# A change to a kernel

A Trainium2 kernel in raw Bass. Each change is traced through the code before it is run; then its result is given, and at the end why.

## The inputs

From the reference program:

~~~python
D_MODEL = 1024
BATCH = 1
SEQ = 512
DEPTH = 2
N_MIXERS = 4
HEAD_DIM = 64
ROPE_THETA = 500000.0
ROT_DIM = HEAD_DIM // 4
Q_BLOCK = 128
A_HEADS = 16
A_KV_HEADS = 4
A_WINDOW = 128
B_HEADS = 16
B_Q_RANK = 384
B_KV_RANK = 256
B_NOPE = 64
B_ROPE = 32
B_V = 64
C_HEADS = 16
C_KV_HEADS = 4
C_CMP_LEN = 32
C_CMP_STRIDE = 16
C_CMP_HIDDEN = 128
C_SEL_LEN = 64
C_N_SEL = 16
C_WINDOW = 512
D_HEADS = 8
D_SUB = 64
M_GROUPS = 4
M_PER_GROUP = 8
M_EXPERTS = M_GROUPS * M_PER_GROUP
M_TOPK = 2
M_HIDDEN = 512
LN_EPS = 1e-5
RMS_EPS = 1e-6
D_MIX = D_MODEL
N_GROUPS = 4
GROUP_WIDTH = D_MIX // N_GROUPS
N_HEADS_GROUP = GROUP_WIDTH // HEAD_DIM
CONF_KERNEL = 31
SHORT_KERNEL = 3
FFN_KERNEL = 3
D_FF = 2816
BLOCK_Q = 128
RET_CHUNK = 128
ROPE_BASE = 10000.0
NORM_EPS = 1e-6
N_IN_SLICES = 12
D_IN = N_IN_SLICES * GROUP_WIDTH
_drawn_inputs = setup_inputs
def setup_inputs(seed=0):
    out = dict(first_inputs(seed))
    for name, value in second_inputs(seed + 1).items():
        if name != "x":
            out[name + "_2"] = value
    return out
def setup_inputs(seed=0):
    import zlib
    import numpy as np
    out = dict(_drawn_inputs(seed))
    spreads = {}
    factors = {'b_q_norm': 7.01, 'b_kv_norm': 3.987, 'conf_dw_b_2': 2.848, 'conf_ln_b_2': 5.999}
    for name, (base, spread) in spreads.items():
        noise = np.random.default_rng([zlib.crc32(name.encode()), seed]).standard_normal(out[name].shape)
        drawn = base * np.exp(spread * noise) if base else spread * noise
        out[name] = jnp.asarray(drawn.astype(out[name].dtype))
    for name, factor in factors.items():
        out[name] = (out[name] * factor).astype(out[name].dtype)
    return out
~~~

## The kernel

This version passes the check below. Parts that the changes do not touch are left out, as marked.

~~~python
import math
from contextlib import ExitStack
import numpy as np
import concourse.bass as bass
from concourse import mybir
F32, BF16, I32, U32 = mybir.dt.float32, mybir.dt.bfloat16, mybir.dt.int32, mybir.dt.uint32
F32R = mybir.dt.float32r
ALU = mybir.AluOpType
ACT = mybir.ActivationFunctionType
AX = mybir.AxisListType
P = 128
SEQ = 512
D = 1024
NT = SEQ // P
ND = D // P
HD = 64
NEG = -1.0e30
DEPTH = 2
# ... lines 19 to 21 left out
B_HEADS, B_QR, B_KVR, B_NOPE, B_ROPE, B_V = 16, 384, 256, 64, 32, 64
GROUPS, PER_GROUP, TOPK, HIDDEN = 4, 8, 2, 512
EXPERTS = GROUPS * PER_GROUP
# ... lines 25 to 50 left out
C_END = C_MASKS + P
# ... lines 52 to 62 left out
    for st in starts:
# ... lines 64 to 94 left out
class Stage:
    def __init__(self, nc, name):
        self.nc, self.name, self.ctx, self.sem_ctx, self.sems = nc, name, ExitStack(), ExitStack(), []
# ... lines 98 to 105 left out
class Link:
    def __init__(self, eng, sem):
        self.eng, self.sem, self.n = eng, sem, 0
# ... lines 109 to 117 left out
class Core:
    def __init__(self, nc, a, out):
        self.nc, self.a, self.out, self.stale = nc, a, out, []
        self.resid = nc.alloc_sbuf_tensor("resid", [P, NT, D], F32)
        self.cst = nc.alloc_sbuf_tensor("cst", [P, C_END], F32)
        self.identb = nc.alloc_sbuf_tensor("identb", [P, P], BF16)
        self.maskab = nc.alloc_sbuf_tensor("maskab", [P, 2 * P], BF16)
# ... lines 125 to 131 stand in the diff
        for st in self.stale:
            for s in st.sems:
                eng.sem_clear(s)
    @property
    def early(self):
        return self.hT[:, :, :].rearrange("p (n a) s -> p n (a s)", n=2)
    def free_stale(self):
# ... lines 139 to 147 stand in the diff
    def ident(self):
        return self.const(C_ID)
def rope_tile(k, dve, link, raw, rot, tables, tmp, rotated):
# ... lines 151 to 153 left out
class Split:
    def __init__(self, st, name, shape):
        self.hi, self.lo = st.sb(name + "_hi", shape, F32R), st.sb(name + "_lo", shape, F32R)
# ... lines 157 to 160 left out
class Plan:
    def __init__(self, k, name, at):
        self.nc, self.name, self.at = k.nc, name, at
    def put(self, name, kb, shape, dt=F32):
        end = int(kb * 1024) + math.prod(shape[1:]) * (2 if dt == BF16 else 4)
        assert int(kb * 1024) % 32 == 0 and self.at + end <= self.nc.sbuf_usable_end, (name, self.at + end)
        return self.nc.alloc_sbuf_tensor_at(f"{self.name}_{name}", shape, dt, offset=self.at + int(kb * 1024))
    def split(self, name, hi_kb, lo_kb, shape):
        return self.put(name + "_hi", hi_kb, shape, F32R), self.put(name + "_lo", lo_kb, shape, F32R)
    def row(self, kb, tensors):
        out, at = [], int(kb * 1024)
# ... lines 172 to 175 left out
class Routing:
    def __init__(self, st, plan, hT, in_blk_kb, in_slot_kb, le_kb, xs_kb, first_kb, then_kb):
        self.hT = hT
# ... lines 179 to 184 left out
        self.ys = plan.put("ys", le_kb - 2, [P, 2, 512], F32R)
        self.sel, self.iota = plan.put("sel", first_kb, [P, SEQ], F32R), plan.put("iota", first_kb + 2, [P, SEQ])
# ... lines 187 to 342 left out
class AfterMix:
    def __init__(self, st, plan, name, gain_kb, small_kb):
        self.gain, self.shift = plan.put(name + "gain", gain_kb, [P, D]), plan.put(name + "shift", gain_kb + 4, [P, D])
        self.gains_at = 32
        self.stats, self.mv, self.lnv, self.rs, self.eps = plan.row(small_kb, [
            (name + n, shape, F32) for n, shape in (("stats", [P, NT, 2, 6]), ("mv", [P, NT, 2]), ("lnv", [P, NT]), ("rs", [P, NT]), ("eps", [P, 1]))])
        (self.gain_in, self.out_made, self.evacuated, self.counted, self.var_ready, self.logged, self.rooted, self.gained, self.normed) = (
            st.sem(name + n) for n in ("gain_in", "out_made", "evacuated", "counted", "var_ready", "logged", "rooted", "gained", "normed_x"))
# ... lines 351 to 353 left out
    def add(self, k, dve, t, half, bank):
        n = 2 * t + half
        part = k.resid[:, t, half * 512:(half + 1) * 512]
        dve.wait_ge(self.out_made, n + 1)
        dve.scalar_tensor_tensor(part, part, ALPHA, k.ps[:, bank, :], ALU.mult, ALU.add).then_inc(self.evacuated, 1)
        dve.wait_ge(self.evacuated, n + 1)
        dve.bn_stats(self.stats[:, t, half, :], part).then_inc(self.counted, 1)
# ... lines 361 to 371 stand in the diff
        act.wait_ge(self.logged, t + 1)
        act.activation(self.rs[:, t:t + 1], self.lnv[:, t:t + 1], ACT.Exp, scale=-0.5).then_inc(self.rooted, 1)
    def norm(self, k, dve, t):
        self.centre(k, dve, t)
        self.finish(k, dve, t)
    def centre(self, k, dve, t):
        if t == 0:
            dve.wait_ge(self.gain_in, self.gains_at)
        dve.wait_ge(self.var_ready, t + 1)
        dve.scalar_tensor_tensor(k.resid[:, t, :], k.resid[:, t, :], self.mv[:, t, 0:1], self.gain[:, :], ALU.subtract, ALU.mult).then_inc(self.gained, 1)
    def finish(self, k, dve, t):
        x = k.resid[:, t, :]
        dve.wait_ge(self.rooted, t + 1)
        dve.wait_ge(self.gained, t + 1)
        dve.scalar_tensor_tensor(x, x, self.rs[:, t:t + 1], self.shift[:, :], ALU.mult, ALU.add).then_inc(self.normed, 1)
    def turn(self, k, pe, rt, t):
        pe.wait_ge(self.normed, t + 1)
        if t:
            pe.wait_ge(rt.taken[0], t)
            pe.wait_ge(rt.taken[1], t)
        for j in range(ND):
            ins = pe.transpose(k.ps[:, 4 + j // 4, (j % 4) * P:(j % 4 + 1) * P], k.resid[:, t, j * P:(j + 1) * P], k.ident)
# ... lines 394 to 414 stand in the diff
WIN_UNITS = [(0, 0, 0), (1, 0, 0), (0, 0, 1), (1, 0, 1), (0, 1, 0), (1, 1, 0), (0, 1, 1), (1, 1, 1),
             (2, 0, 0), (2, 0, 1), (2, 1, 0), (2, 1, 1), (3, 0, 0), (3, 0, 1), (3, 1, 0), (3, 1, 1)]
WIN_DONE = [max(u for u, (n, _, _) in enumerate(WIN_UNITS) if n == t) + 1 for t in range(NT)]
def window_layer(k, base, layer, r, weights):
    st = Stage(k.nc, "win")
    plan = Plan(k, "win", base)
# ... lines 421 to 423 left out
    raw = plan.put("raw", 80, [P, 2, 2048])
    o = [plan.split(f"o{t}", 96 + 8 * t, 100 + 8 * t, [P, ND, P]) for t in range(NT)]
    qT, kT, v = plan.put("q", 128, [P, ND, SEQ]), plan.put("k", 144, [P, 2, SEQ]), plan.put("v", 148, [P, NT, GW])
# ... lines 427 to 433 stand in the diff
        "ident_in", "cst_in", "tab_in", "sink_in", "cast", "x_turned", "x_hi", "x_lo", "hi_made", "lo_made", "proj", "v_kept", "bare_kept",
        "rotated", "placed", "scored", "maxed", "expd", "normed", "turned", "turned_kept", "mixed", "o_hi", "o_lo", "cleared", "half_hi", "half_lo", "chain", "upper_used"))
    x_in, loaded = [st.sem(f"x{t}") for t in range(NT)], [st.sem(f"loaded{n}") for n in range(2)]
    a = k.a
    K, V, Q, O = 0, 1, 2, 6
# ... lines 439 to 444 left out
    cols = lambda t: slice(t * P, (t + 1) * P)
# ... lines 446 to 452 left out
    with k.nc.Block(no_gpsimd_drain=True) as block:
        @block.sync
        def _(sp):
            def load(p):
# ... lines 457 to 462 left out
                elif p < O:
                    gp, half = (p - Q) // 2, (p - Q) % 2
                    for g in range(2):
                        at = HD * (8 * gp + 4 * g + 2 * half)
                        sp.dma_start(dst.rearrange("p (g j c) -> p g j c", g=2, j=ND)[:, g],
                                     a["a_w_in"][0, :, at:at + 2 * HD].rearrange("(j p) c -> p j c", p=P)).then_inc(loaded[p % 2], 16)
                else:
                    gp, half = (p - O) // 2, (p - O) % 2
                    for g in range(2):
                        row = HD * (8 * gp + 4 * g + 2 * half)
# ... lines 473 to 708 left out
            def high(p):
                free = {3: 2, 4: 6, 5: 8, 6: 10, 7: 12, 8: 14, 9: 14}
                if p in free:
                    act.wait_ge(proj, free[p])
                act.wait_ge(loaded[p % 2], loads_of(p))
                act.activation(laid(p, pieces[p][0][:, :]), as_read(p), ACT.Copy).then_inc(hi_made, 1)
# ... lines 715 to 816 left out
            def split_low(t):
                dve.wait_ge(x_hi, t + 1)
                dve.tensor_tensor(x[1][:, :, cols(t)], by_column(t), x[0][:, :, cols(t)].bitcast(F32), ALU.subtract).then_inc(x_lo, 1)
# ... lines 820 to 946 left out
    def __init__(self, nc, name):
        self.slots = nc.alloc_sbuf_tensor(f"{name}_slots", [P, 2, COLS], F32)
        self.weight, self.token = self.slots[:, 0, :], self.slots[:, 1, :]
        self.take = nc.alloc_sbuf_tensor(f"{name}_take", [P, COLS], I32)
        self.expert = nc.alloc_sbuf_tensor(f"{name}_expert", [1, COLS], I32)
        self.blocks = nc.alloc_sbuf_tensor(f"{name}_blocks", [1, 1], I32)
        self.early_in = nc.alloc_semaphore(f"{name}_early_in")
        self.rows_in = nc.alloc_semaphore(f"{name}_rows_in")
        self.x_dram = nc.dram_tensor(f"{name}_x", (SEQ, D), F32, kind="Internal").ap()
        self.half_rows = self.x_dram.rearrange("s (h d) -> (s h) d", h=2)
class ExpertWeights:
    def __init__(self, k, st):
        self.k = k
        more = st.sb("weights", [P, WEIGHT_SETS - 1, 6, 2048])
        sets = [k.ring[:, :, :]] + [more[:, s] for s in range(WEIGHT_SETS - 1)]
        self.gate_up = [[w[:, 2 * m:2 * m + 2, :].rearrange("p s (j c) -> p (s j) c", c=HIDDEN) for m in range(2)] for w in sets]
        self.down = [w[:, 4:6, :].rearrange("p s (j c) -> p (s j) c", c=D) for w in sets]
        self.loaded = [[st.sem(f"loaded{s}_{c}") for c in range(6)] for s in range(WEIGHT_SETS)]
        self.ahead = [st.sem(f"ahead{c}") for c in range(2)]
        self.used = [[st.sem(f"used{s}_{c}") for c in range(6)] for s in range(WEIGHT_SETS)]
    def load(self, sp, layer, s, e, before, chunks=range(6)):
# ... lines 968 to 989 left out
def for_each_block(eng, n, body, turns_done=0):
# ... lines 991 to 995 left out
    with eng.Fori(0, n) as q:
        body(LAST_SET, q + TURNS, q + (EXPERTS - 1))
def experts(k, layer, r, rt, weights, early, held, cl):
    st = Stage(k.nc, f"moe{layer}")
# ... lines 1000 to 1006 stand in the diff
         "tick_sp", "tick_pool", "tick_pe", "chain", "expert_set", "grown", "first_hi"))
# ... lines 1008 to 1010 left out
    loaded, used = weights.loaded, weights.used
    count = dict(min_val=1, max_val=MAX_BLOCKS - EXPERTS + 1)
    TURN, GATE, DOWN, UP_BANK = 0, 1, 2, 3
    gate_out = lambda rows: k.ps[rows, GATE, 256:512]
    turned = k.ps[:, TURN:GATE + 1, 0:256]
# ... lines 1016 to 1018 left out
    with k.nc.Block(no_gpsimd_drain=True) as block:
        @block.sync
        def _(sp):
# ... lines 1022 to 1064 left out
        def _(pe):
# ... lines 1066 to 1085 left out
            def gate_up(s, times, c, ahead):
                out, piece = (gate_out, up_out)[c // 2], piece_in(s, times, c, ahead)
                for i in range(4):
                    j = 4 * (c % 2) + i
# ... lines 1090 to 1096 stand in the diff
                    wait_then_tick(pe, parts_made, 3 * b + 4, tick_pe)
# ... lines 1098 to 1104 stand in the diff
                    gate_up(s, times, c, ahead)
                    if c == 1 and later(b):
                        combine(b - 1, 0)
# ... lines 1108 to 1126 left out
            for s in range(WEIGHT_SETS):
                body(s, 0, s)
# ... lines 1129 to 1136 stand in the diff
            act.preload_act_table_set("silu_and_others")
            k.clear_stale(act)
            def body(s, times, b):
                act.wait_ge(used[s][1], times + 1)
                act.activation(silu[:, :], gate_out(every), ACT.Silu).then_inc(silued, 1)
                act.wait_ge(used[s][5], times + 1)
                for h in range(2):
# ... lines 1144 to 1153 stand in the diff
            link = Link(dve, chain)
            dve.sem_inc(parts_made, 1)
            dve.wait_ge(rows_turned, 1)
            dve.tensor_copy(xsT[:, :, :].rearrange("p (c i) s -> p c (i s)", c=2), turned).then_inc(xsT_kept, 1)
# ... lines 1158 to 1163 left out
            def add(b, t):
                row = k.resid[:, t, :].rearrange("p (h c) -> p h c", h=2)
                dve.wait_ge(combined, 4 * b + t + 1)
                dve.tensor_tensor(row, row, sums(t), ALU.add).then_inc(added, 1)
            def body(s, times, b):
# ... lines 1169 to 1183 left out
                dve.tensor_scalar(sel[:, :], iota[:, :], slot[:, 1, :], None, ALU.is_equal).then_inc(parts_made, 1)
                for h in range(2):
                    high, low = slice(64 * h, 64 * h + 64), slice(64 - 64 * h, P - 64 * h)
                    dve.wait_ge(ys_kept, 2 * b + h + 1)
                    dve.tensor_tensor(ys[low, h, :], k.ps[high, DOWN, :], ys[high, h, :].bitcast(F32), ALU.subtract).then_inc(parts_made, 1)
            for s in range(WEIGHT_SETS):
# ... lines 1190 to 1196 stand in the diff
DOWN_CUTS = (0, 256, 512, B_QR + B_KVR + B_ROPE)
def down_piece(k, p):
    return k.a["b_w_down"][0, :, DOWN_CUTS[p]:DOWN_CUTS[p + 1]].rearrange("(j p) c -> p j c", p=P), ND
LAT_UNITS = [(n, g) for n in range(NT) for g in range(4)]
def latent_layer(k, base, layer, cl, r, weights):
    st = Stage(k.nc, "lat")
    plan = Plan(k, "lat", base)
    x = plan.split("x", 0, 16, [P, ND, SEQ])
    downs = cl.split + [plan.split("d2", 64, 69, [P, 1280])]
    raw = plan.put("raw", 80, [P, 2, 2048])
# ... lines 1207 to 1215 left out
    outs = [plan.split(f"w_o{c}", 16 + 16 * c, 24 + 16 * c, [P, 2048]) for c in range(4)]
    sq, rstd = plan.put("sq", 176, [P, SEQ]), plan.put("rstd", 142, [P, SEQ])
    hT = plan.put("hT", 96, [P, ND, SEQ])
# ... lines 1219 to 1225 stand in the diff
        st.sem(n) for n in (
            "tab_in", "small_in", "fresh", "cleared", "hi_made", "lo_made", "x_turned", "x_hi", "x_lo", "down", "c_kept", "squared", "summed",
            "logged", "rooted", "scaled", "c_hi", "c_lo", "up", "bare_kept", "rotated", "placed", "kr_made", "q_kept", "k_kept", "v_kept", "scored",
            "maxed", "expd", "normed", "turned", "turned_kept", "mixed", "o_hi", "o_lo", "chain", "upper_used"))
    loaded = [st.sem(f"loaded{n}") for n in range(2)]
    a = k.a
    DOWN, UQ, UKV, O = 0, 3, 6, 8
# ... lines 1233 to 1241 left out
    cols = lambda t: slice(t * P, (t + 1) * P)
    units = LAT_UNITS
    scale = (B_NOPE + B_ROPE) ** -0.5
# ... lines 1245 to 1258 left out
    split = lambda p: UQ <= p < O
    def done_of(p):
        return sum(2 if split(n) else 1 for n in range(p + 1))
# ... lines 1262 to 1269 left out
    with k.nc.Block(no_gpsimd_drain=True) as block:
        @block.sync
        def _(sp):
            def load(p):
# ... lines 1274 to 1286 left out
                sp.dma_start(dst, src).then_inc(loaded[p % 2], 16)
            def keep_rows(t):
                sp.wait_ge(am.normed, t + 1)
                sp.dma_start(r.x_dram[t * P:(t + 1) * P, :], k.resid[:, t, :]).then_inc(rt.x_out, 16)
            with k.nc.allow_non_contiguous_dma(reason="640 gains, one to a partition"):
                sp.dma_start(gains[:, 0:3], a["b_q_norm"][0].rearrange("(j p) -> p j", p=P)).then_inc(small_in, 16)
# ... lines 1293 to 1298 stand in the diff
            for p in range(4, O + 4):
                load(p)
# ... lines 1301 to 1303 left out
            sp.wait_ge(lo_made, done_of(O + 3))
# ... lines 1305 to 1322 left out
        def _(pool):
# ... lines 1324 to 1332 left out
        def _(pe):
# ... lines 1334 to 1338 left out
            def down_tile(m, part):
                p = m // 2
                pe.wait_ge(lo_made, done_of(p))
                hi, lo = [y[:, 0:size(p)].rearrange("p (j c) -> p j c", j=ND) for y in downs[p]]
                at = m * P - cuts[p]
                for j in range(ND):
                    ins = split_matmul(pe, k.ps[0:down_rows(m), m, part], [y[:, j, at:at + down_rows(m)] for y in (hi, lo)], [y[:, j, part] for y in x],
                                       j == 0, j == ND - 1)
                return ins
# ... lines 1348 to 1399 left out
            def turn(u, second):
                n, g = units[u]
                done = turns_to(u) + second
                pe.wait_ge(normed, u + 1)
                if done:
                    pe.wait_ge(turned_kept, done)
                for kt in range(2 * second, min(2 * second + 2, n + 1)):
                    for i in range(4):
                        ins = pe.transpose(k.ps[:, 4 + kt % 2, i * P:(i + 1) * P], probs[:, i, cols(kt)], k.ident)
                ins.then_inc(turned, 1)
            def mix(u):
# ... lines 1411 to 1415 left out
                for pair in range(2):
                    for kt in range(n + 1):
                        for half in range(2):
                            i = 2 * pair + half
                            at = B_V * (4 * g + i)
# ... lines 1421 to 1423 left out
            def out_part(t, e):
# ... lines 1425 to 1434 left out
                for j in range(2 * quarter, 2 * quarter + 2):
                    if t == 0 and half == 0 and j % 2 == 0:
                        pe.wait_ge(lo_made, done_of(O + j // 2))
# ... lines 1438 to 1440 left out
                    ins.then_inc(am.out_made, 1)
# ... lines 1442 to 1454 stand in the diff
            for m in range(6):
                down_tile(m, second if m < 4 else slice(0, SEQ)).then_inc(down, 1)
# ... lines 1457 to 1507 left out
        def _(act):
# ... lines 1509 to 1511 left out
            def high(p):
                if p in (UQ, UQ + 1):
                    act.wait_ge(lo_made, done_of(1))
                elif p == UKV:
                    act.wait_ge(down, 6)
                elif p in (O, O + 1):
                    act.wait_ge(kr_made, 4)
# ... lines 1519 to 1525 stand in the diff
                        act.activation(dst, one, ACT.Copy).then_inc(hi_made, 1)
                else:
                    act.activation(whole(p, 0), src, ACT.Copy).then_inc(hi_made, 1)
            def keep_down(m):
                n = down_rows(m)
                act.wait_ge(down, m + 1)
                act.activation(c_raw[0:n, m, :], k.ps[0:n, m, :], ACT.Copy).then_inc(c_kept, 1)
# ... lines 1533 to 1536 left out
            def root(lat):
                act.wait_ge(summed, (3, 5)[lat])
                if lat:
                    act.wait_ge(scaled, 3)
                act.activation(rstd[:, :], k.ps[:, 6 + lat, :], ACT.Ln, scale=1.0 / (B_QR, B_KVR)[lat], bias=rms_eps[:, 0:1]).then_inc(logged, 1)
                act.wait_ge(logged, lat + 1)
                act.activation(rstd[:, :], rstd[:, :], ACT.Exp, scale=-0.5).then_inc(rooted, 1)
# ... lines 1544 to 1569 left out
            def keep_turned(u):
                n = units[u][0]
                for second in range(2 if n >= 2 else 1):
                    nk = min(2, n + 1 - 2 * second)
                    act.wait_ge(turned, turns_to(u) + second + 1)
                    if u and not second:
                        act.wait_ge(mixed, u)
                    act.activation(probsT[:, 2 * second:2 * second + nk, :], k.ps[:, 4:4 + nk, :], ACT.Copy).then_inc(turned_kept, 1)
            def out_high(u):
                n, g = units[u]
                act.wait_ge(mixed, u + 1)
# ... lines 1581 to 1597 stand in the diff
            keep_down(1)
# ... lines 1599 to 1647 left out
            rt.exps(act)
# ... lines 1649 to 1658 stand in the diff
            def low(p):
                dve.wait_ge(hi_made, done_of(p))
                src = source(p)
                if split(p):
                    for lo, hi, one in zip(stores(p, 1), stores(p, 0), parts(p, src)):
                        dve.tensor_tensor(lo, one, hi.bitcast(F32), ALU.subtract).then_inc(lo_made, 1)
# ... lines 1665 to 1670 left out
            def latent_low(m):
                hi, lo = [(y[:, m, :] if m < 3 else None) for y in c_q] if m < 3 else [y[:, m - 3, :] for y in c_kv]
# ... lines 1673 to 1694 left out
            def norms(u):
# ... lines 1696 to 1700 left out
                ins.then_inc(normed, 1)
            def out_low(u):
                n, g = units[u]
# ... lines 1704 to 1726 stand in the diff
            low(4)
# ... lines 1728 to 1772 left out
GATE, CONV, SBQ, SBK, SBV, RQ, RK, RV, RG, SCC, SCH, SCB = range(N_SLICES)
# ... lines 1774 to 1781 left out
TRI_AT = (0, 512, 896, 1152)
TRI = 1280
CHUNKS, CHUNK_WIDE = ((0,), (1,), (2, 3)), (512, 384, 384)
# ... lines 1785 to 1787 left out
    def __init__(self, st, name, mix, norm):
        self.mix, self.norm = mix, norm
        self.squared, self.rooted, self.added = (st.sem(f"{name}_{n}") for n in ("squared", "rooted", "added"))
        if norm:
            self.scaled, self.turned, self.h_hi, self.h_lo = (st.sem(f"{name}_{n}") for n in ("scaled", "turned", "h_hi", "h_lo"))
        self.step = mix + norm
# ... lines 1794 to 1807 left out
def second_block(k, cl):
    st = Stage(k.nc, "l")
    raw = st.sb("raw", [P, 2, 2048])
    par, eps, ln_eps = st.sb("par", [P, DEPTH, 3, P]), st.sb("eps", [P, 1]), st.sb("ln_eps", [P, 1])
    ss, sd, rs = (st.sb(n, [P, 5, 2, NT]) for n in ("ss", "sd", "rs"))
    h, w = Split(st, "h", [P, ND, SEQ]), Split(st, "w", [P, 2, 2048])
    plan = Plan(k, "l", k.nc.sbuf_base)
# ... lines 1815 to 1831 left out
    first = cl.split
# ... lines 1833 to 1844 left out
    cm = AfterMix(st, plan, "c", 0, 84)
# ... lines 1846 to 1852 left out
    views = lambda n, j: [x.rearrange("p (j c) -> p j c", j=j) for x in ring[n]]
    loaded, hi_made, lo_made = [st.sem(f"loaded{n}") for n in range(2)], st.sem("hi_made"), st.sem("lo_made")
    rows_in, par_turned, par_kept, first_gain, end_gain_in, chain, stored, cleared, later_summed, fresh = (
        st.sem(n) for n in ("rows_in", "par_turned", "par_kept", "first_gain", "end_gain_in", "chain", "stored", "cleared", "later_summed", "fresh"))
    last_half, half_squared, half_mean, by_gain = (st.sem(n) for n in ("last_half", "half_squared", "half_mean", "by_gain"))
    opening = Rounds(st, "open", False, True)
    used_before = [s for stage in k.stale for s in stage.sems]
    k.free_stale()
    sig = [Signals(st, l) for l in range(DEPTH)]
# ... lines 1862 to 1864 left out
    index_of = lambda g: order_of_rounds.index(g)
    before_layer = lambda l: ending[l - 1] if l else opening
# ... lines 1867 to 1872 left out
    unit_bank = lambda u: u if u < 8 else u % 2
    up_bank = lambda i, q: 4 * (i % 2) + q
    xn_of = lambda g: out_xn if g in outer else end_xn
# ... lines 1876 to 1884 left out
    with k.nc.Block() as block:
# ... lines 1886 to 1956 left out
        def _(pe):
            def turn(g, t):
                pe.wait_ge(g.scaled, t + 1)
                for j in range(ND):
                    ins = pe.transpose(k.ps[:, 2 * t + j // 4, (j % 4) * P:(j % 4 + 1) * P], xn_of(g)[t % 2][:, j * P:(j + 1) * P], k.ident)
                ins.then_inc(g.turned, 1)
            def ready(l, n):
                pe.wait_ge(lo_made, PIECES * l + n + 1)
            def unit(l, u, cols=slice(0, SEQ)):
# ... lines 1966 to 1975 left out
            def up_unit(l, i, q, cols):
                whi, wlo = views(AT_UP + 2 * i + q // 2, ND)
                m = q % 2
                for j in range(ND):
                    ins = split_matmul(pe, k.ps[:, up_bank(i, q), cols], [x[:, j, m * P:(m + 1) * P] for x in (whi, wlo)],
                                       (h.hi[:, j, cols], h.lo[:, j, cols]), j == 0, j == ND - 1)
# ... lines 1982 to 1988 stand in the diff
                    for t in turns[q]:
                        turn(g, t)
                pe.wait_ge(g.h_lo, NT)
                for q in range(4):
                    one(q, slice(2 * P, SEQ)).then_inc(made, 1)
            def mixer(l):
# ... lines 1995 to 2004 left out
                def pair_scores(tile, c, keys, queries, masked, made):
                    for kt in CHUNKS[c]:
                        at = TRI_AT[kt] - TRI_AT[CHUNKS[c][0]]
# ... lines 2008 to 2223 left out
            def turn_parameters():
                pe.wait_ge(rows_in, DEPTH * 11 * 16)
                for l in range(DEPTH):
# ... lines 2227 to 2237 stand in the diff
                project_out(l)
                feed_forward(l)
        @block.scalar
        def _(act):
            def high(l, n):
# ... lines 2243 to 2264 left out
                elif n >= 4:
                    act.wait_ge(x.proj, DONE[n - 2])
                elif n >= 2:
                    if l:
                        act.wait_ge(sig[l - 1].down_made, NT)
# ... lines 2270 to 2284 stand in the diff
                    act.activation(junk[:, :], tile_banks(t), ACT.Square, accum_out=ss[:, r, 0, t:t + 1]).then_inc(g.squared, 1)
                    root(g, 0, t)
                if g.norm:
                    act.wait_ge(g.added if g.mix else cm.normed, t + 1)
                    act.activation(junk[:, :], k.resid[:, t, :], ACT.Square, accum_out=ss[:, r, g.mix, t:t + 1]).then_inc(g.squared, 1)
# ... lines 2290 to 2442 left out
            def feed_forward(l):
                x = sig[l]
                for i in range(STEPS):
# ... lines 2446 to 2458 left out
                    for m in range(2):
                        act.wait_ge(x.product, 2 * i + m + 1)
                        act.activation(act_t[0][:, 2 * i + m, :], conv_of(m), ACT.Copy).then_inc(x.act_hi, 1)
                for d in range(2, STEPS):
                    high(l, AT_DOWN + d)
            def keep_parameters():
                for l in range(DEPTH):
                    act.wait_ge(par_turned, l + 1)
                    for s in range(3):
# ... lines 2468 to 2488 stand in the diff
                x = sig[l]
# ... lines 2490 to 2499 left out
        def _(dve):
            link = Link(dve, chain)
            def low(l, n):
                m = PIECES * l + n
                hi, lo = ring[n]
# ... lines 2505 to 2510 left out
            def finish(g, t):
# ... lines 2512 to 2520 left out
            def split_low(g, t):
                dve.wait_ge(g.h_hi, t + 1)
                dve.tensor_tensor(tile_cols(h.lo, t), by_column(t), tile_cols(h.hi, t).bitcast(F32), ALU.subtract).then_inc(g.h_lo, 1)
# ... lines 2524 to 2674 left out
            def feed_forward(l):
                x = sig[l]
                for i in range(STEPS):
# ... lines 2678 to 2690 left out
                    for m in range(2):
                        dve.wait_ge(x.act_hi, 2 * i + m + 1)
# ... lines 2693 to 2728 stand in the diff
                mixer(l)
                low(l, AT_UP)
                low(l, AT_UP + 1)
                dve.wait_ge(sig[l].gains_in, 32)
                finish_all(outer[l], lambda n: None)
                feed_forward(l)
                dve.wait_ge(end_gain_in, 32 if l + 1 < DEPTH else 16 * (2 * DEPTH - 1))
# ... lines 2736 to 2741 left out
def program(nc, a, out):
# ... lines 2743 to 2745 left out
    first = Stage(nc, "first")
# ... lines 2747 to 2754 stand in the diff
    def held_second(sp):
        weights.load(sp, 1, 1, 1, lambda c: None, range(5, 6))
        weights.load_ahead(sp, 1)
    rt = window_layer(k, base, 0, routes[0], weights)
    experts(k, 0, routes[0], rt, weights, lambda n: down_piece(k, n), held_first, openings[0])
    rt = latent_layer(k, base, 1, openings[0], routes[1], weights)
# ... lines 2761 to 2780 left out
~~~

## The check

Each version is built for the chip and then run in the instruction-level simulator with its race detector on. The run must end, and the outputs must be finite and agree with the reference within bounds. A version can fail by a data race, a semaphore race, a deadlock, NaN or inf, wrong values, a read of memory that it has not written, or a refusal by the build. The simulator fills memory that was never written with NaN and refuses most reads of bytes that still belong to an earlier tile.

## Change 1, to the kernel above

~~~diff
--- before.py
+++ after.py
@@ -125,7 +125,8 @@
         self.masksb = nc.alloc_sbuf_tensor("masksb", [P, P], BF16)
         self.rankb = nc.alloc_sbuf_tensor("rankb", [P, 2, P], BF16)
         self.ps = nc.alloc_psum_tensor("ps", [P, 8, 512], F32)
-        self.gain_in, self.summed, self.added = (nc.alloc_semaphore(n) for n in ("gain_in", "summed", "added"))
+        self.moments = nc.alloc_sbuf_tensor("moments", [P, 3, NT], F32)
+        self.gain_in, self.summed, self.added, self.meaned, self.squared = (nc.alloc_semaphore(n) for n in ("gain_in", "summed", "added", "meaned", "squared"))
     def attention_buffers(self, st):
         self.hT, self.ring = st.sb("hT", [P, ND, SEQ]), st.sb("ring", [P, 6, 2048])
     def clear_stale(self, eng):
@@ -139,9 +140,9 @@
         for st in self.stale:
             st.sem_ctx.close()
         self.stale = []
-    def run_on(self, pe, n):
+    def run_on(self, pe, n, bank=6):
         for _ in range(n):
-            pe.matmul(self.ps[:, 6, :], self.ident, self.cst[:, 0:512], start=True, stop=True)
+            pe.matmul(self.ps[:, bank, :], self.ident, self.cst[:, 0:512], start=True, stop=True)
     def const(self, at, n=P):
         return self.cst[:, at:at + n]
     @property
@@ -361,11 +362,6 @@
         if half:
             dve.wait_ge(self.counted, n + 1)
             dve.bn_aggr(self.mv[:, t, :], self.stats[:, t, :, :]).then_inc(self.var_ready, 1)
-    def stats_of_rows(self, k, dve, t):
-        for half in range(2):
-            dve.bn_stats(self.stats[:, t, half, :], k.resid[:, t, half * 512:(half + 1) * 512]).then_inc(self.counted, 1)
-        dve.wait_ge(self.counted, 2 * t + 2)
-        dve.bn_aggr(self.mv[:, t, :], self.stats[:, t, :, :]).then_inc(self.var_ready, 1)
     def root(self, act, t):
         act.wait_ge(self.var_ready, t + 1)
         act.activation(self.lnv[:, t:t + 1], self.mv[:, t, 1:2], ACT.Ln, bias=self.eps[:, 0:1]).then_inc(self.logged, 1)
@@ -394,21 +390,49 @@
             if j % 4 == 3:
                 ins.then_inc(rt.turned, 1)
 class Opening:
-    def __init__(self, k, plan, norm, gain_kb, raw, split_kb):
-        self.norm, self.plan, self.raw = norm, plan, raw
+    def __init__(self, k, plan, norm, table, gain_kb, raw, junk, split_kb):
+        self.norm, self.plan, self.table, self.raw, self.junk = norm, plan, table, raw, junk
         self.gain, self.shift = plan.put("gain", gain_kb, [P, D]), plan.put("shift", gain_kb + 4, [P, D])
         self.split = [plan.split(f"first{n}", hi, lo, [P, 2048]) for n, (hi, lo) in enumerate(split_kb)]
-        self.gain_in, self.summed, self.added = k.gain_in, k.summed, k.added
+        self.gain_in, self.summed, self.added, self.meaned, self.squared = k.gain_in, k.summed, k.added, k.meaned, k.squared
     def load_gains(self, k, sp):
         for vector, name in ((self.gain, "ln_g"), (self.shift, "ln_b")):
             sp.dma_start(vector[:, :], k.a[name][self.norm, 1:2, :].to_broadcast([P, D])).then_inc(self.gain_in, 16)
     def lend(self, norm):
         norm.gain, norm.shift, norm.gain_in, norm.gains_at = self.gain, self.shift, self.gain_in, 32 * (self.norm + 1)
+    def times(self, t):
+        return NT * self.norm + t + 1
+    def last_tiles(self, k, pe):
+        pe.wait_ge(self.added, self.times(1))
+        for t in range(2, NT):
+            for h in range(2):
+                ins = pe.matmul(k.ps[:, 2 * t + h, :], self.sel[:, t * P:(t + 1) * P], self.ys[:, h, :], start=True, stop=True)
+            ins.then_inc(self.summed, 1)
     def add(self, k, dve, t):
-        n, row = 2 * self.norm + t - 1, k.resid[:, t, :].rearrange("p (h c) -> p h c", h=2)
-        dve.wait_ge(self.summed, n)
-        dve.tensor_tensor(row, row, k.ps[:, 2 * t:2 * t + 2, :], ALU.add).then_inc(self.added, 1)
-        dve.wait_ge(self.added, n)
+        row = k.resid[:, t, :].rearrange("p (h c) -> p h c", h=2)
+        bank = 2 * t if t >= 2 else 4 + 2 * t
+        if t >= 2:
+            dve.wait_ge(self.summed, 2 * self.norm + t - 1)
+        dve.scalar_tensor_tensor(row, row, 1.0, k.ps[:, bank:bank + 2, :], ALU.mult, ALU.add, accum_out=k.moments[:, 0, t:t + 1]).then_inc(self.added, 1)
+        dve.wait_ge(self.added, self.times(t))
+        dve.tensor_scalar(k.moments[:, 1, t:t + 1], k.moments[:, 0, t:t + 1], -1.0 / D, None, ALU.mult).then_inc(self.meaned, 1)
+    def square(self, k, act, t):
+        act.wait_ge(self.meaned, self.times(t))
+        if self.times(t) > 1:
+            act.wait_ge(self.squared, self.times(t) - 1)
+        act.activation(self.junk[:, :], k.resid[:, t, :], ACT.Square, bias=k.moments[:, 1, t:t + 1], accum_out=k.moments[:, 2, t:t + 1]).then_inc(self.squared, 1)
+    def deviation(self, k, act, norm, t, func, eps):
+        act.wait_ge(self.squared, self.times(t))
+        act.activation(norm.lnv[:, t:t + 1], k.moments[:, 2, t:t + 1], func, scale=1.0 / D, bias=eps[:, 0:1]).then_inc(norm.logged, 1)
+    def root(self, k, act, norm, t):
+        self.deviation(k, act, norm, t, ACT.Ln, norm.eps)
+        act.wait_ge(norm.logged, t + 1)
+        act.activation(norm.rs[:, t:t + 1], norm.lnv[:, t:t + 1], ACT.Exp, scale=-0.5).then_inc(norm.rooted, 1)
+    def centre(self, k, dve, norm, t):
+        if t == 0:
+            dve.wait_ge(norm.gain_in, norm.gains_at)
+        dve.wait_ge(self.squared, self.times(t))
+        dve.scalar_tensor_tensor(k.resid[:, t, :], k.resid[:, t, :], k.moments[:, 1, t:t + 1], self.gain[:, :], ALU.add, ALU.mult).then_inc(norm.gained, 1)
 def take_turned(k, copy, eng, rt, t, half):
     eng.wait_ge(rt.turned, 2 * t + half + 1)
     copy(rt.hT[:, 4 * half:4 * half + 4, t * P:(t + 1) * P], k.ps[:, 4 + half, :].rearrange("p (j c) -> p j c", j=4)).then_inc(rt.taken[half], 1)
@@ -427,7 +451,7 @@
     probs, probsT = plan.put("probs", 152, [P, 2, 4, 2 * P]), plan.put("probsT", 160, [P, 2, 4 * P])
     bare, tmp, tables = plan.put("bare", 164, [P, 2, SEQ]), plan.put("tmp", 168, [P, 2, SEQ]), plan.put("tables", 172, [P, 2, SEQ])
     am = AfterMix(st, plan, "m", 164, 181)
-    rt = Routing(st, plan, k.hT, 160, 164, 172, 168, 178.25, 174.375)
+    rt = Routing(st, plan, k.hT, 160, 164, 172, 168, 178.125, 174.375)
     sinks, mx, nm, sm, es, rd = plan.row(181.5, [("sinks", [P, A_HEADS], F32)] + [(n, [P, 2, 4], F32) for n in ("mx", "nm", "sm", "es", "rd")])
     (ident_in, cst_in, tab_in, sink_in, cast, x_turned, x_hi, x_lo, hi_made, lo_made, proj, v_kept, bare_kept, rotated, placed, scored, maxed,
      expd, normed, turned, turned_kept, mixed, o_hi, o_lo, cleared, half_hi, half_lo, chain, upper_used) = (st.sem(n) for n in (
@@ -1000,7 +1024,7 @@
     xs, xsT = rt.xs, st.sb("xsT", [P, ND, SLOTS])
     silu, hid, hidT = st.sb("silu", [P, 256]), st.sb("hid", [P, 256]), st.sb("hidT", [P, 2, P])
     take, slot = st.sb("take", [P, 1], I32), st.sb("slot", [P, 2, 1])
-    ys, sel, iota = rt.ys, rt.sel, rt.iota
+    ys, sel, iota = cl.ys, cl.sel, _ = rt.ys, rt.sel, rt.iota
     (take_set, slot_set, rows_turned, xsT_kept, silued, hid_kept, hid_turned, hidT_kept, ys_kept, parts_made, combined, added, tick_sp, tick_pool, tick_pe, chain,
      expert_set, grown, first_hi) = (st.sem(n) for n in (
          "take_set", "slot_set", "rows_turned", "xsT_kept", "silued", "hid_kept", "hid_turned", "hidT_kept", "ys_kept", "parts_made", "combined", "added",
@@ -1090,7 +1114,7 @@
                     for h in range(2):
                         ins = pe.matmul(out(slice(64 * h, 64 * h + 64)), xsT[:, j, :], piece[:, i, 256 * h:256 * h + 256], start=j == 0, stop=j == ND - 1)
                 ins.then_inc(used[s][c], 1)
-            def combine(b, second, last=False):
+            def combine(b, second):
                 if second or later(b):
                     wait_then_tick(pe, added, 4 * b + 2 * second, tick_pe)
                 if not second:
@@ -1098,7 +1122,7 @@
                 for t in (2 * second, 2 * second + 1):
                     for h in range(2):
                         ins = pe.matmul(sums(t)[:, h, :], sel[:, t * P:(t + 1) * P], ys[:, h, :], start=True, stop=True)
-                    ins.then_inc(cl.summed if last and second else combined, 1)
+                    ins.then_inc(combined, 1)
             def body(s, times, b, ahead=False):
                 wait_then_tick(pe, xsT_kept, b + 1, tick_pe)
                 for c in range(4):
@@ -1129,8 +1153,7 @@
             for s in range(WEIGHT_SETS):
                 body(s, 1, WEIGHT_SETS + s, ahead=s == 0)
             for_each_block(pe, n, body, 2)
-            for second in range(2):
-                combine(n + (EXPERTS - 2), second, last=True)
+            combine(n + (EXPERTS - 2), 0)
         @block.scalar
         def _(act):
             n = act.value_load(r.blocks[0:1, 0:1], **count)
@@ -1144,10 +1167,12 @@
                     rows_ = slice(64 * h, 64 * h + 64)
                     act.activation(ys[rows_, h, :], k.ps[rows_, DOWN, :], ACT.Copy).then_inc(ys_kept, 1)
             for_each_block(act, n, body)
+            act.preload_act_table_set(cl.table)
             act.wait_ge(r.early_in, 32)
-            for m in range(2):
-                act.activation(cl.split[m][0][:, :], cl.raw[:, m, :], ACT.Copy).then_inc(first_hi, 1)
-            act.wait_ge(first_hi, 2)
+            act.activation(cl.split[0][0][:, :], cl.raw[:, 0, :], ACT.Copy).then_inc(first_hi, 1)
+            for t in range(2):
+                cl.square(k, act, t)
+            act.wait_ge(first_hi, 1)
         @block.vector
         def _(dve):
             n = dve.value_load(r.blocks[0:1, 0:1], **count)
@@ -1190,7 +1215,8 @@
                 body(s, 0, s)
             for_each_block(dve, n, body, 1)
             for t in range(2):
-                add(n + (EXPERTS - 2), t)
+                dve.wait_ge(combined, 4 * n + 4 * (EXPERTS - 2) + t + 1)
+                cl.add(k, dve, t)
     k.free_stale()
     st.retire(k)
 SECOND_AT = 83 * 1024 + 544
@@ -1219,7 +1245,7 @@
     cm = AfterMix(st, plan, "c", 170, 180.75)
     am = AfterMix(st, plan, "m", 170, 181.25)
     cl.lend(cm)
-    rt = Routing(st, plan, hT, 160, 164, 172, 168, 178.25, 174.375)
+    rt = Routing(st, plan, hT, 160, 164, 172, 168, 178.125, 174.375)
     gains, nm, sm, rd, rms_eps = plan.row(180.25, [("gains", [P, 5], F32), ("nm", [P, 4], F32), ("sm", [P, 4], F32), ("rd", [P, 4], F32), ("rms_eps", [P, 1], F32)])
     (tab_in, small_in, fresh, cleared, hi_made, lo_made, x_turned, x_hi, x_lo, down, c_kept, squared, summed, logged, rooted, scaled, c_hi, c_lo,
      up, bare_kept, rotated, placed, kr_made, q_kept, k_kept, v_kept, scored, maxed, expd, normed, turned, turned_kept, mixed, o_hi, o_lo, chain, upper_used) = (
@@ -1293,6 +1319,7 @@
                 sp.dma_start(gains[:, 3:5], a["b_kv_norm"][0].rearrange("(j p) -> p j", p=P)).then_inc(small_in, 16)
             load(2)
             load(3)
+            sp.wait_ge(cl.summed, 2)
             rt.load_router(k, sp, layer)
             sp.wait_ge(down, 2)
             sp.dma_start(tables[:, :, :], a["k_ropeb"]).then_inc(tab_in, 16)
@@ -1442,13 +1469,21 @@
                 elif (t, e) == (3, 3):
                     ins.then_inc(upper_used, 1)
             first, second = slice(0, 2 * P), slice(2 * P, SEQ)
+            cl.last_tiles(k, pe)
+            k.run_on(pe, 4, bank=0)
             turn_x(0)
             turn_x(1)
             pe.wait_ge(x_lo, 2)
-            down_tile(0, first)
+            for low in range(2):
+                if low:
+                    pe.wait_ge(lo_made, done_of(0))
+                for m in range(2):
+                    weights_of = [y[:, :].rearrange("p (j c) -> p j c", j=ND) for y in downs[0]][low][:, :, m * P:(m + 1) * P]
+                    for j in range(ND):
+                        for y in x[:1] if low else x:
+                            pe.matmul(k.ps[:, m, first], weights_of[:, j, :], y[:, j, first], start=not low and j == 0 and y is x[0], stop=low == 1 and j == ND - 1)
+            down_tile(2, first)
             turn_x(2)
-            down_tile(1, first)
-            down_tile(2, first)
             turn_x(3)
             down_tile(3, first)
             pe.wait_ge(x_lo, NT)
@@ -1519,7 +1554,8 @@
                     act.wait_ge(up, UP[("qn", 7)] + 1)
                 elif p >= O + 2:
                     act.wait_ge(up, len(kinds))
-                act.wait_ge(loaded[p % 2], 16 * (p // 2))
+                if p >= 2:
+                    act.wait_ge(loaded[p % 2], 16 * (p // 2))
                 src = source(p)
                 if split(p):
                     for dst, one in zip(stores(p, 0), parts(p, src)):
@@ -1581,17 +1617,19 @@
                 if n >= 2:
                     act.wait_ge(am.out_made, 2 * (n - 1))
                 act.activation(o[0][:, 2 * g:2 * g + 2, cols(n % 2)], k.ps[:, 6, 0:2 * P].rearrange("p (i q) -> p i q", i=2), ACT.Copy).then_inc(o_hi, 1)
-            act.sem_inc(hi_made, 2)
-            act.preload_act_table_set("natural_log_exp_and_others")
+            act.sem_inc(hi_made, 1)
             act.wait_ge(cleared, 3)
-            cm.root(act, 0)
-            cm.root(act, 1)
+            cl.root(k, act, cm, 0)
+            cl.root(k, act, cm, 1)
             split_high(0)
             split_high(1)
+            high(1)
+            cl.square(k, act, 2)
+            cl.root(k, act, cm, 2)
             high(2)
-            cm.root(act, 2)
+            cl.square(k, act, 3)
+            cl.root(k, act, cm, 3)
             split_high(2)
-            cm.root(act, 3)
             split_high(3)
             high(3)
             keep_down(0)
@@ -1649,10 +1687,6 @@
         @block.vector
         def _(dve):
             link = Link(dve, chain)
-            def stats(t):
-                if t >= 2:
-                    cl.add(k, dve, t)
-                cm.stats_of_rows(k, dve, t)
             def split_low(t):
                 dve.wait_ge(x_hi, t + 1)
                 dve.tensor_tensor(x[1][:, :, cols(t)], by_column(t), x[0][:, :, cols(t)].bitcast(F32), ALU.subtract).then_inc(x_lo, 1)
@@ -1704,23 +1738,21 @@
                 dve.wait_ge(o_hi, u + 1)
                 at = o[1][:, 2 * g:2 * g + 2, cols(n % 2)], o[0][:, 2 * g:2 * g + 2, cols(n % 2)].bitcast(F32)
                 dve.tensor_tensor(at[0], k.ps[:, 6, 0:2 * P].rearrange("p (i q) -> p i q", i=2), at[1], ALU.subtract).then_inc(o_lo, 1)
-            stats(0)
-            cm.centre(k, dve, 0)
+            cl.centre(k, dve, cm, 0)
+            cl.centre(k, dve, cm, 1)
             cm.finish(k, dve, 0)
-            stats(1)
-            cm.centre(k, dve, 1)
             cm.finish(k, dve, 1)
             split_low(0)
+            split_low(1)
             low(0)
-            split_low(1)
+            cl.add(k, dve, 2)
             low(1)
-            stats(2)
-            cm.centre(k, dve, 2)
+            cl.centre(k, dve, cm, 2)
+            cl.add(k, dve, 3)
             cm.finish(k, dve, 2)
-            stats(3)
-            cm.centre(k, dve, 3)
+            cl.centre(k, dve, cm, 3)
+            cm.finish(k, dve, 3)
             split_low(2)
-            cm.finish(k, dve, 3)
             split_low(3)
             low(2)
             low(3)
@@ -1982,7 +2014,18 @@
                 return ins
             def in_halves(l, g, one, piece, made, turns=((), (), (3,), ())):
                 pe.wait_ge(g.h_lo, 2)
-                for q in range(4):
+                if g is opening:
+                    for low in range(2):
+                        if low:
+                            ready(l, 0)
+                        for q in range(2):
+                            weights_of = views(0, ND)[low][:, :, q * P:(q + 1) * P]
+                            for j in range(ND):
+                                for y in (h.hi,) if low else (h.hi, h.lo):
+                                    pe.matmul(k.ps[:, unit_bank(q), 0:2 * P], weights_of[:, j, :], y[:, j, 0:2 * P],
+                                              start=not low and j == 0 and y is h.hi, stop=low == 1 and j == ND - 1)
+                    turn(g, 2)
+                for q in range(2 if g is opening else 0, 4):
                     if q % 2 == 0:
                         ready(l, piece + q // 2)
                     one(q, slice(0, 2 * P))
@@ -2227,11 +2270,13 @@
                     for s in range(3):
                         ins = pe.transpose(k.ps[:, 6 + l, s * P:s * P + n_par[s]], rows[0:n_par[s], l, s, :], k.cst[0:n_par[s], C_ID:C_ID + n_par[s]])
                     ins.then_inc(par_turned, 1)
+            cl.last_tiles(k, pe)
+            k.run_on(pe, 4, bank=0)
             turn(opening, 0)
             turn(opening, 1)
             pe.wait_ge(fresh, 1)
             for l in range(DEPTH):
-                in_halves(l, before_layer(l), lambda q, cols: unit(l, q, cols), 0, sig[l].proj, *([((), (2,), (3,), ())] if l == 0 else []))
+                in_halves(l, before_layer(l), lambda q, cols: unit(l, q, cols), 0, sig[l].proj, *([((), (), (3,), ())] if l == 0 else []))
                 if l == 0:
                     turn_parameters()
                 mixer(l)
@@ -2270,15 +2315,16 @@
                 elif l:
                     act.wait_ge(sig[l - 1].down_used, 4 + 2 * n)
                 m = PIECES * l + n
-                act.wait_ge(loaded[m % 2], 16 * (m // 2))
+                if m >= 2:
+                    act.wait_ge(loaded[m % 2], 16 * (m // 2))
                 act.activation(ring[n][0], piece(m), ACT.Copy).then_inc(hi_made, 1)
             def root(g, n, t):
                 r, v = index_of(g), g.step * t + n + 1
                 act.wait_ge(g.squared, v)
                 act.activation(sd[:, r, n, t:t + 1], ss[:, r, n, t:t + 1], ACT.Sqrt, scale=1.0 / D, bias=eps[:, 0:1]).then_inc(g.rooted, 1)
             def finish(g, t, made):
-                junk, r = xn_of(g)[t % 2], index_of(g)
-                if t >= 2:
+                junk, r = cl.junk if g is opening else xn_of(g)[t % 2], index_of(g)
+                if t >= 2 and g is not opening:
                     act.wait_ge(g.turned if g.norm else g.added, t - 1)
                 if g.mix:
                     act.wait_ge(made, t + 1)
@@ -2468,21 +2514,23 @@
                         ins = act.activation(par[:, l, s, 0:n_par[s]], k.ps[:, 6 + l, s * P:s * P + n_par[s]], ACT.Copy)
                     ins.then_inc(par_kept, 1)
             def deviation(t):
-                act.wait_ge(cm.var_ready, t + 1)
-                act.activation(cm.lnv[:, t:t + 1], cm.mv[:, t, 1:2], ACT.Sqrt, bias=ln_eps[:, 0:1]).then_inc(cm.logged, 1)
-            act.sem_inc(hi_made, 2)
+                cl.deviation(k, act, cm, t, ACT.Sqrt, ln_eps)
+            act.sem_inc(hi_made, 1)
             act.wait_ge(cleared, 2)
             deviation(0)
+            deviation(1)
             finish(opening, 0, None)
-            deviation(1)
             finish(opening, 1, None)
             split_high(opening, 0)
             split_high(opening, 1)
+            high(0, 1)
+            cl.square(k, act, 2)
             deviation(2)
+            cl.square(k, act, 3)
+            deviation(3)
             finish(opening, 2, None)
-            deviation(3)
+            finish(opening, 3, None)
             split_high(opening, 2)
-            finish(opening, 3, None)
             split_high(opening, 3)
             act.wait_ge(fresh, 1)
             for l in range(DEPTH):
@@ -2693,36 +2741,34 @@
                         dve.tensor_tensor(act_t[1][:, 2 * i + m, :], conv_of(m), act_t[0][:, 2 * i + m, :].bitcast(F32), ALU.subtract).then_inc(x.act_lo, 1)
                 for d in range(2, STEPS):
                     low(l, AT_DOWN + d)
-            def stats(t):
-                if t >= 2:
-                    cl.add(k, dve, t)
-                cm.stats_of_rows(k, dve, t)
             def centre(t):
-                cm.centre(k, dve, t)
+                cl.centre(k, dve, cm, t)
             def normed(t):
                 dve.wait_ge(cm.logged, t + 1)
                 dve.reciprocal(cm.rs[:, t:t + 1], cm.lnv[:, t:t + 1]).then_inc(cm.rooted, 1)
                 cm.finish(k, dve, t)
-            for t in range(2):
-                stats(t)
-                centre(t)
-                normed(t)
+            centre(0)
+            centre(1)
+            normed(0)
+            normed(1)
             dve.wait_ge(first_gain, 16)
+            dve.wait_ge(cl.summed, 2 * DEPTH)
             finish(opening, 0)
             finish(opening, 1)
             split_low(opening, 0)
+            split_low(opening, 1)
             low(0, 0)
-            split_low(opening, 1)
+            cl.add(k, dve, 2)
             low(0, 1)
-            stats(2)
             centre(2)
+            cl.add(k, dve, 3)
             normed(2)
-            stats(3)
-            finish(opening, 2)
             centre(3)
             normed(3)
+            for t in range(2, NT):
+                dve.wait_ge(opening.turned, t - 1)
+                finish(opening, t)
             split_low(opening, 2)
-            finish(opening, 3)
             split_low(opening, 3)
             dve.wait_ge(fresh, 1)
             for l in range(DEPTH):
@@ -2747,8 +2793,9 @@
     k.attention_buffers(first)
     weights = ExpertWeights(k, first)
     at = [Plan(k, "open0", base), Plan(k, "open1", base + SECOND_AT)]
-    openings = [Opening(k, at[0], 0, 144, at[0].put("raw", 112, [P, 2, 2048]), ((32, 40), (48, 56))),
-                Opening(k, at[1], 1, 36, k.early, ((8, 52), (16, 60)))]
+    junk = at[0].put("junk", 165.5, [P, D], BF16)
+    openings = [Opening(k, at[0], 0, "natural_log_exp_and_others", 144, at[0].put("raw", 112, [P, 2, 2048]), junk, ((32, 40), (48, 56))),
+                Opening(k, at[1], 1, "sqrt_and_others", 36, k.early, junk, ((8, 52), (16, 60)))]
     def held_first(sp):
         weights.load(sp, 0, 2, 2, lambda c: None, range(1, 2))
         weights.load_ahead(sp, 0)
~~~

### Trace

**1. Hunks in order.**
- Core: adds `moments` [P,3,NT] F32 (48 bytes a partition) and semaphores `meaned`, `squared`. `run_on` gains `bank`.
- AfterMix: `stats_of_rows` goes.
- Opening: `table`, `junk`, `last_tiles` (banks 4 to 7), new `add`, `square`, `deviation`, `root`, `centre`.
- Both Routings: `first_kb` 178.25 becomes 178.125, moving `sel` and `iota`.
- Experts: `cl.ys`/`cl.sel` are set. PE's final combine covers tiles 0 and 1 only; ACT makes one early high part and two squares; DVE calls `cl.add`.
- Latent: router load waits on `summed`. PE gets `last_tiles`, warm-up on bank 0 and an open-coded first piece; ACT and DVE are reordered.
- Second block: the same, plus one shared junk tile.
- Program: `junk`, BF16 [P,1024], at 165.5 KB.

**2. Space.** `sel` takes 2 KB at 178.125 and `iota` ends at 182.125. That top falls by 128 bytes while `moments` lifts the base by 48, or 64 if padded to 32. 178.125·1024 = 182400 is a multiple of 32. The row at 174.375 is left out, so its end against 178.125 cannot be formed. In latent, `sq` ends at 178 and `gains` starts at 180.25, both clear of `sel`.

**3. Does `junk` hit an experts tensor?** The matmul with `xsT[:, j, :]` writes 64 rows, so SLOTS is 64 and `xsT` is 2 KB. Three sets at 48 KB plus `hT` 16 KB give 160 KB if `WEIGHT_SETS` is 3. `xsT`, `silu`, `hid`, `hidT` then reach 165, and `take`, `slot` add a few bytes. `junk` begins at 165.5 and ends at 167.5, below `xs` at 168.

**4. Last combine in experts.** With b = n+30, `combine(n + (EXPERTS - 2), 0)` waits `added` ≥ 4b, the adds of blocks 0 to b-1, and `parts_made` ≥ 3b+4. DVE makes 1+3(b+1) = 3b+4. It increments `combined` to 4b+1 and 4b+2; the DVE waits are `4 * n + 4 * (EXPERTS - 2) + t + 1`, the same numbers.

`sums` is unseen. The old code sent tiles 2 and 3 to banks 2t = 4 and 6 through the same helper, with the second half waiting for the first two adds. Banks `4 + 2 * t` for tiles 0 and 1 fit that reuse.

**5. Does `last_tiles` overwrite unread sums?** It waits `added` ≥ times(1), that is 2 in norm 0 and 6 in norm 1 (four adds a norm). Both readers of banks 4 to 7 are then complete. `summed` goes 1, 2, then 3, 4; `add` waits 2·norm+t-1, giving 1, 2, 3, 4. SP's wait of 2 and DVE's `2 * DEPTH` = 4 match. PE had already waited for `parts_made`, so its `ys` and `sel` are complete.

**6. Arithmetic.** The accumulator gives the row sum, `-1.0 / D` makes it -mean, Square with that bias sums to D·variance, and `scale=1.0 / D` plus eps restores the variance. Centre adds -mean and multiplies by the gain. The `add` has one SBUF tensor and one PSUM tensor, so VectorE's limit of one PSUM input holds. Same-engine read-after-write is not safe by queue order, as the Trainium skill on VectorE warns. Here `added` guards the sum, `meaned` guards the bias and `squared` guards the variance. The accumulator outputs are F32; only the discarded elementwise output is BF16.

**7. `squared` and junk reuse.** times(t) runs 1 to 4, then 5 to 8. Each `square` waits for the count before it. In the second block, `finish(opening, 0)` and `(opening, 1)` share `cl.junk`, where alternating tiles stood. `root` waits `g.squared`, which orders the next Square; the call for the norm branch is left out, though the mix branch shows the pattern. `deviation(3)` waits squared 8 before `finish(opening, 2)`.

The removed ACT wait on `g.turned` protected `xn` reuse. DVE now has `dve.wait_ge(opening.turned, t - 1)` directly before `finish(opening, t)` for t = 2, 3. The other rounds that go through `finish` keep the ACT wait.

**8. Latent deadlock trace.** ACT: roots 0 and 1 (squared already 2), splits 0 and 1, `high(1)`, which brings `hi_made` to 2, then square 2 (needs meaned 3). DVE: centres and finishes 0 and 1, split lows, `low(0)` (hi_made 1), add 2, `low(1)` (2), centre 2 (squared 3), add 3, finish 2 (rooted 3), centre 3 (squared 4). PE: summed 2, turns 0 and 1, hi passes after x_lo 2, low pass after lo_made 1, `down_tile(2)` after lo_made 2, turn 2. ACT reaches `split_high(2)` after root 3, which needs no later PE work. No cycle shows. `high(2)` needs SP's `load(2)`, issued before SP's new wait; that load's own waits are left out.

**9. Early read of `downs[0]` high.** PE no longer waits `lo_made` first. Its x_lo 2 comes from DVE after ACT's `x_hi`, and ACT earlier executed `act.wait_ge(first_hi, 1)`, so the write is ordered. For piece 1, `high(1)` feeds `low(1)`, which precedes `down_tile(2)`. In the second block `raw` (2·2048 F32) appears to lie on `k.early`: its printed tensors sum to 69152 bytes, which is SECOND_AT minus 16 KB. Slot 1 was already read there by `low(0, 1)`.

**10. Accumulation groups.** Bank m gets start only at low=0, j=0, the high x. The low pass adds with no start and nothing else writes bank 0 or 1 between. Products are hi·hi, hi·lo, lo·hi. The skill's PSUM page says a start clears bits over the bank, not data, so the later half's start leaves the finished first half intact. Warm-up on bank 0 precedes real use.

In the second block `turn(g, 2)` uses banks 4 and 5 after scaled 3, hence after add 2. The loop from q=2 uses banks 2 and 3, whose turn was drained by h_lo 2. All four `made` increments remain.

**11. Second-block progress.** DVE `low(0, 0)` needs hi_made 1; ACT's `high(0, 1)` gives 2. Meaned 7 precedes squared 7, logged 3, normed 3. Meaned 8 follows `centre(2)`, needing squared 7. `finish(opening, 2)` needs turned 1, from PE's turn 0. `turn(opening, 2)` needs lo_made 1 and scaled 3, both reachable.

**12. Overwrites of `ys`, `sel`.** The router load and DVE's `xn` writes wait on `summed`. Early pool writes in latent are left out, as are the second block's allocations around `junk`. Nothing printed puts a writer there.

**13. Weighing.** No printed line yields a fault. The riskiest new access is PE reading `ys` and `sel` one block later, closed by `sp.wait_ge(cl.summed, 2)` and `dve.wait_ge(cl.summed, 2 * DEPTH)`. The residual risk is an unseen overlap with `junk` or the shifted `sel`. The forecast is a pass.

Verdict before the run: it passes the check (chance of passing: 77 in 100).

### Result

The version passed the check. It also gave the right result on a Trainium2 chip.

## Why change 1 passed

A near version failed with a data race:

~~~text
RaceCondition: Single-core race (core 0)
READ(resid) without proper synchronization with prior op WRITE(resid) which is DVE instruction #684, but this READ is only synchronized with DVE instructions through #682.
[cut]
~~~

From that version to this one:

~~~diff
--- before.py
+++ after.py
@@ -432,5 +432,5 @@
         if t == 0:
             dve.wait_ge(norm.gain_in, norm.gains_at)
-        dve.wait_ge(self.meaned, self.times(t))
+        dve.wait_ge(self.squared, self.times(t))
         dve.scalar_tensor_tensor(k.resid[:, t, :], k.resid[:, t, :], k.moments[:, 1, t:t + 1], self.gain[:, :], ALU.add, ALU.mult).then_inc(norm.gained, 1)
 def take_turned(k, copy, eng, rt, t, half):
@@ -2025,4 +2025,5 @@
                                     pe.matmul(k.ps[:, unit_bank(q), 0:2 * P], weights_of[:, j, :], y[:, j, 0:2 * P],
                                               start=not low and j == 0 and y is h.hi, stop=low == 1 and j == ND - 1)
+                    turn(g, 2)
                 for q in range(2 if g is opening else 0, 4):
                     if q % 2 == 0:
@@ -2276,5 +2277,5 @@
             pe.wait_ge(fresh, 1)
             for l in range(DEPTH):
-                in_halves(l, before_layer(l), lambda q, cols: unit(l, q, cols), 0, sig[l].proj, *([((), (2,), (3,), ())] if l == 0 else []))
+                in_halves(l, before_layer(l), lambda q, cols: unit(l, q, cols), 0, sig[l].proj, *([((), (), (3,), ())] if l == 0 else []))
                 if l == 0:
                     turn_parameters()
~~~

The easiest break is in-place reuse of `k.resid[:, t, :]` by two engines. ACT's `square` reads the row with `bias=k.moments[:, 1, t:t + 1]`, while DVE's `centre` overwrites that same row. Both become ready once `meaned` arrives. The line that keeps them apart is in `centre`: `dve.wait_ge(self.squared, self.times(t))`. It makes DVE wait until ACT's read of the row is complete.

The near version waited there on `meaned`, which DVE itself had incremented. Its message is a READ of `resid` not ordered with the WRITE by DVE instruction #684, synchronized only through #682. Likely #684 is a `centre` and #682 the `tensor_scalar` that increments `meaned` for the same tile. The distance of two fits tile 2, with a low-part instruction between them, and it equally fits tile 3 of the latent layer, with `cm.finish(k, dve, 2)` between them. The message does not name the tile, the block or the reader.

The other two differing lines concern progress. The loop over q starts at 2 for `opening`, so a turn of tile 2 listed under q = 1 would never be issued. `turn(g, 2)` now stands before the loop and the list is `((), (), (3,), ())`. The effect of that omission alone was not run.

The deciding rule comes from code and message: a write that follows another engine's read must be ordered after that read's completion. The simulator pass is separate from the correct result reported on the chip.

The trace in hindsight. The forecast was right, but the trace never named the main risk. Step 6 says "`squared` guards the variance", and step 8 counts "centre 2 (squared 3)". Neither says that this wait keeps DVE's overwrite behind ACT's read of `resid`. Step 13 names `ys` and `sel` instead. Steps 10 and 11 did check `turn(g, 2)`.

Step 9's "its printed tensors sum to 69152 bytes" holds only for the second block's printed `st.sb` and `Split` tensors other than `raw`, with each size rounded up to 32 bytes. With `raw` they come to 85536, which is `SECOND_AT`. The sum does not by itself place `raw` on `k.early`, since the value of `base` is left out. Step 3 guessed `WEIGHT_SETS` as 3, step 4 guessed the banks of `sums`, and steps 7, 8 and 12 touched left-out lines. The pass shows no fault detected from the `junk` placement or the moved `sel`.

To carry over. When a statistic moves to a second engine that reads a row which the first engine then overwrites in place, check that the overwrite waits for that reader's completion, and not only for the value which both engines use. When a loop's start index moves, check that work listed under the skipped indices is still issued.
